# A change to a kernel

A Trainium2 kernel in Tile for eight cores. Each change is traced through the code before it is run; then its result is given, and at the end why.

## The inputs

From the reference program:

~~~python
D_MODEL = 1024
BATCH = 1
SEQ = 2048
DEPTH = 1
CHUNK = 64
N_MIXERS = 4
HEAD_DIM = 64
MIX_WIDTH = D_MODEL
MEM_LEN = 256
X_HEADS = 4
X_WIDTH = X_HEADS * HEAD_DIM
BRANCH_WIDTH = MIX_WIDTH + X_WIDTH
SG_BLOCK = 128
SG_GROUPS = 8
SG_GROUP_CH = MIX_WIDTH // SG_GROUPS
SWA_WINDOW = 128
SWA_Q_HEADS = MIX_WIDTH // HEAD_DIM
SWA_KV_HEADS = 2
SWA_GROUP = SWA_Q_HEADS // SWA_KV_HEADS
WINDOW_CHUNKS = SWA_WINDOW // CHUNK
BAND = (WINDOW_CHUNKS + 1) * CHUNK
REL_BUCKETS = 32
REL_MAX_DIST = 128
CONV_WIDTH = 31
SHORT_CONV_WIDTH = 3
D_FF = -(-8 * D_MODEL // (3 * 256)) * 256
DEEPNORM_ALPHA = (2 * DEPTH) ** 0.25
DEEPNORM_BETA = (8 * DEPTH) ** -0.25
LN_EPS = 1e-5
NEG_INF = -1e30
N_PER_TYPE = tuple(len(range(m, DEPTH, N_MIXERS)) for m in range(N_MIXERS))
kernel_name = 'hybrid_chunk_causal_interleaved_trunk'
_first_inputs = setup_float32
_narrow_inputs = setup_float32
~~~

The reference program's inputs, by name, type and shape, before any split over the cores:

~~~text
x: bfloat16 [1, 2048, 1024]
mem: bfloat16 [1, 256, 1024]
a_w_in: bfloat16 [1, 1024, 2304]
a_v_ln_g: bfloat16 [1, 1024]
a_v_ln_b: bfloat16 [1, 1024]
a_w_s: bfloat16 [1, 8, 128, 128]
a_b_s: bfloat16 [1, 8, 128]
b_w_in: bfloat16 [0, 1024, 1536]
b_sinks: bfloat16 [0, 16]
rel_bias: bfloat16 [32, 16]
c_w_in: bfloat16 [0, 1024, 2304]
c_conv_w: bfloat16 [0, 31, 1024]
c_conv_b: bfloat16 [0, 1024]
c_ln_g: bfloat16 [0, 1024]
c_ln_b: bfloat16 [0, 1024]
d_w_in: bfloat16 [0, 1024, 3328]
d_conv_w: bfloat16 [0, 3, 1024]
w_mem_kv: bfloat16 [1, 1024, 512]
w_o: bfloat16 [1, 1280, 1024]
ln1_g: bfloat16 [1, 1024]
ln1_b: bfloat16 [1, 1024]
ffn_w_in: bfloat16 [1, 1024, 5632]
ffn_w_down: bfloat16 [1, 2816, 1024]
ln2_g: bfloat16 [1, 1024]
ln2_b: bfloat16 [1, 1024]
~~~

## The kernel

This version passes the check below.

~~~python
from contextlib import ExitStack
import concourse.bass as bass
import concourse.tile as tile
from concourse import mybir
from concourse.libnrt import PhysicalAddress, logical_to_physical_core_id
from concourse.masks import make_identity
from concourse.replica_groups import get_dma_mask_from_physical
F32 = mybir.dt.float32
F32R = mybir.dt.float32r
BF16 = mybir.dt.bfloat16
AF = mybir.ActivationFunctionType
OP = mybir.AluOpType
AX = mybir.AxisListType
P = 128
ALPHA = 2.0 ** 0.25
EPS = 1e-5
GROUPS = [list(range(8))]
KT = 8
NF = 22
DFF = 2816
J0 = 4
NWARM = 5
PIECES = [(0, 64), (64, 64), (128, 32), (160, 32), (192, 32), (224, 32)]
def input_shard_spec():
    return {
        "x": (None, ("core_a", "core_b", "hbm"), None),
        "mem": (None, "core_a", None),
        "a_w_s": (None, ("core_a", "core_b", "hbm"), None, None),
        "a_b_s": (None, ("core_a", "core_b", "hbm"), None),
        "a_v_ln_b": (None, ("core_a", "core_b", "hbm")),
        "w_mem_kv": (None, None, ("core_b", "hbm")),
    }
def kernel(tc, ins, outs):
    nc = tc.nc
    out = outs[0]
    x, mem = ins["x"], ins["mem"]
    w_in = ins["a_w_in"][0].rearrange("(k p) n -> p k n", p=P)
    w_kv = ins["w_mem_kv"][0].rearrange("(p k) n -> p k n", p=P)
    w_o = ins["w_o"][0].rearrange("(k p) n -> p k n", p=P)
    w_f = ins["ffn_w_in"][0].rearrange("(k p) n -> p k n", p=P)
    w_d = ins["ffn_w_down"][0].rearrange("(k p) n -> p k n", p=P)
    with (
        tc.tile_pool(name="const", bufs=1) as cp,
        tc.tile_pool(name="act", bufs=1) as ap,
        tc.tile_pool(name="tmp", bufs=2) as tp,
        tc.tile_pool(name="wts", bufs=14) as wp,
        tc.tile_pool(name="mm", bufs=4, space=bass.MemoryType.PSUM) as pp,
        tc.tile_pool(name="acc", bufs=4, space=bass.MemoryType.PSUM) as pacc,
        tc.manual_schedule(),
    ):
        def wslot(name):
            return wp.tile([P, KT, 256], BF16, name=name, tag="w")
        def ps(shape, dt=F32, name="ps"):
            return pp.tile(shape, dt, name=name, tag="mm")
        def pa(shape, dt=F32, name="pa"):
            return pacc.tile(shape, dt, name=name, tag="acc")
        ident = cp.tile([P, P], BF16, name="ident")
        make_identity(nc, ident[:])
        ones = cp.tile([P, 512], BF16, name="ones")
        nc.vector.memset(ones[:], 1.0)
        mhalf = cp.tile([P, 1], F32, name="mhalf")
        nc.vector.memset(mhalf[:], -0.5)
        eps = cp.tile([P, 1], F32, name="eps")
        nc.vector.memset(eps[:], EPS)
        wmine = ap.tile([P, 2, P], BF16, name="wmine")
        nc.vector.memset(wmine[64:128, 0, 0:64], 0.0)
        wg = ap.tile([P, 8, 2, P], BF16, name="wg")
        kvT = ap.tile([P, P], F32, name="kvT")
        kvg = ap.tile([P, 8, P], F32, name="kvg")
        exchange = ExitStack()
        xc = exchange.enter_context(tc.collective(replica_groups=GROUPS, shared_outs=[wg[:], kvg[:]], sems=2))
        scr = cp.tile([P, 1], F32, name="scr")
        def preload(func):
            nc.scalar.activation(out=scr[:], in_=eps[:], func=func)
        def load_in(c, parts=1, mid=None, gate=False):
            w = wslot(f"win{c}")
            n = KT // parts
            if gate:
                nc.gpsimd.memset(w[0:1, 0, 0:1], 0.0)
            for i in range(parts):
                if i == 1 and mid is not None:
                    mid()
                nc.sync.dma_start(out=w[:, i * n:(i + 1) * n, :], in_=w_in[:, i * n:(i + 1) * n, c * 256:(c + 1) * 256])
            return lambda k: w[:, k, :]
        x_sb = [ap.tile([P, 1024], BF16, name=f"x{t}") for t in range(2)]
        mem_sb = ap.tile([P, 1024], BF16, name="mem_sb")
        wkv_sb = ap.tile([P, KT, P], BF16, name="wkv_sb")
        ws_sb = ap.tile([P, P], BF16, name="ws_sb")
        vgb = cp.tile([P, P], BF16, name="vgb")
        lhs2 = cp.tile([P, P], BF16, name="lhs2")
        rhs2 = cp.tile([P, P], BF16, name="rhs2")
        nc.vector.memset(lhs2[:], 1.0)
        nc.vector.memset(rhs2[:], 0.0)
        nc.gpsimd.memset(vgb[:], 0.0)
        bc = {nm: cp.tile([P, 1024], BF16, name=nm + "_bc") for nm in ("ln1_g", "ln1_b")}
        bp = {(nm, w): cp.tile([P, w], BF16, name=f"{nm}_bp{w}") for nm in ("ln2_g", "ln2_b") for w in (512, 256)}
        def load_bc(nm):
            nc.sync.dma_start(out=bc[nm][:], in_=ins[nm][0:1, :].to_broadcast([P, 1024]))
        preload(AF.Gelu_apprx_tanh)
        def small_loads():
            nc.sync.dma_start(out=lhs2[0:1, :], in_=ins["a_v_ln_b"][0:1, :])
            nc.sync.dma_start(out=rhs2[1:2, :], in_=ins["a_b_s"][0])
        win = {}
        for t in range(2):
            nc.sync.dma_start(out=x_sb[t][:], in_=x[0, t * P:(t + 1) * P, :])
        win[4] = load_in(4, 2, lambda: nc.sync.dma_start(out=ws_sb[:], in_=ins["a_w_s"][0, 0]))
        win[5] = load_in(5, 2, small_loads)
        win[6] = load_in(6, 2, lambda: nc.sync.dma_start(out=mem_sb[:], in_=mem[0]))
        nc.sync.dma_start(out=wkv_sb[:], in_=w_kv)
        win[7] = load_in(7)
        warm = ps([P, 512], name="warm")
        for _ in range(NWARM):
            nc.tensor.matmul(warm[:], ones[:, 0:P], ones[:], start=True, stop=True)
        def transpose_rows(src, dst, cols):
            n = src.shape[0]
            for h in range(2):
                tps = ps([P, 4, n], BF16, name="tps")
                for k in range(4):
                    nc.tensor.transpose(tps[:, k, :], src[:, 4 * h + k, :], ident[0:n, 0:n])
                if h == 0:
                    nc.vector.tensor_copy(dst[h][:, :, cols], tps[:])
                else:
                    nc.scalar.copy(dst[h][:, :, cols], tps[:])
        def pair_tile(shape, name):
            return [ap.tile(shape, BF16, name=f"{name}{h}") for h in range(2)]
        def rstd_pool(mv):
            ve = tp.tile([P, 1], F32, name="ve", tag="ve")
            nc.gpsimd.tensor_scalar(out=ve[:], in0=mv[:, 1:2], scalar1=EPS, scalar2=None, op0=OP.add)
            rs = tp.tile([P, 1], F32, name="rs", tag="rs")
            nc.gpsimd.tensor_tensor(out=rs[:], in0=ve[:], in1=mhalf[:], op=OP.pow)
            return rs
        def aggr(st):
            mv = tp.tile([P, 2], F32, name="mv", tag="mv")
            nc.vector.bn_aggr(out=mv[:], in_=st[:].rearrange("p a b -> p (a b)"))
            return mv
        xT = pair_tile([P, 4, 256], "xT")
        z = [ap.tile([P, 1024], F32, name=f"z{t}", tag=f"ze{t}") for t in range(2)]
        def xTs(k, s):
            return xT[k // 4][:, k % 4, s]
        def rows(t):
            return slice(t * P, (t + 1) * P)
        def v_mm(pv, c, t, ks):
            for k in ks:
                nc.tensor.matmul(pv[:], xTs(k, rows(t)), win[4 + c](k), start=(k == 0), stop=(k == KT - 1))
        def v_gelu(pv, c, t):
            nc.scalar.activation(out=z[t][:, c * 256:(c + 1) * 256], in_=pv[:], func=AF.Gelu_apprx_tanh)
        def v_chunk(c, mid=None):
            pvs = [pa([P, 256], name="pv") for _ in range(2)]
            for ks in (range(0, 4), range(4, 8)) if c < 3 else (range(8),):
                for t in range(2):
                    v_mm(pvs[t], c, t, ks)
                if ks[-1] == 3 and mid is not None:
                    mid()
            for t in range(2):
                v_gelu(pvs[t], c, t)
        for t in range(2):
            transpose_rows(x_sb[t][:].rearrange("p (k c) -> p k c", k=KT), xT, rows(t))
        vcol = cp.tile([P, 24], F32, name="vcol")
        def group_weights():
            wps = ps([P, P], BF16, name="wps")
            nc.tensor.transpose(wps[:], ws_sb[:], ident[:])
            nc.vector.tensor_copy(wmine[0:64, 0, :], wps[0:64, :])
            nc.vector.tensor_copy(wmine[64:128, 0, 64:128], wps[64:128, 64:128])
        v_chunk(0, group_weights)
        prow = ps([P, P], name="prow")
        nc.tensor.matmul(prow[:], ones[:, 0:P], wmine[:, 0, :], start=True, stop=True)
        nc.vector.tensor_copy(rhs2[0:1, :], prow[0:1, :])
        def group_bias():
            pbias = ps([P, P], name="pbias")
            nc.tensor.matmul(pbias[:], lhs2[:], rhs2[:], start=True, stop=True)
            nc.vector.tensor_copy(wmine[:, 1, :], pbias[:])
        v_chunk(1, group_bias)
        inc = xc.remote_dma_broadcast_einops(wg[:].rearrange("p r a i -> p r (a i)"), wmine[:].rearrange("p a i -> p (a i)"), remote_sem=xc.sems[0], repeat="R p f -> S p R f")
        xc.wait_inc(xc.sems[0], inc, acquire=[wg[:]])
        memT = pair_tile([P, 4, P], "memT")
        win[8] = load_in(8)
        win[0] = load_in(0)
        for i, nm in enumerate(("a_v_ln_g", "ln1_g", "ln1_b")):
            nc.sync.dma_start(out=vgb[8 * i:8 * i + 8, :], in_=ins[nm][0].rearrange("(g c) -> g c", c=P))
        win[1] = load_in(1)
        stv = [tp.tile([P, 2, 6], F32, name=f"stv{t}", tag=f"stv{t}") for t in range(2)]
        for t in range(2):
            nc.vector.bn_stats(out=stv[t][:, 0, :], in_=z[t][:, 0:512])
        v_chunk(2, lambda: transpose_rows(mem_sb[:].rearrange("p (c k) -> p k c", k=KT), memT, slice(0, P)))
        pkv = ps([P, P], name="pkv")
        for k in range(KT):
            nc.tensor.matmul(pkv[:], wkv_sb[:, k, :], memT[k // 4][:, k % 4, :], start=(k == 0), stop=(k == KT - 1))
        nc.vector.tensor_copy(kvT[:], pkv[:])
        inc = xc.remote_dma_broadcast_einops(kvg[:], kvT[:], remote_sem=xc.sems[1], repeat="R p f -> S p R f")
        xc.wait_inc(xc.sems[1], inc, acquire=[kvg[:]])
        exchange.close()
        win[2] = load_in(2, gate=True)
        win[3] = load_in(3)
        wo = []
        def load_wo(c):
            w = wslot(f"wo{c}")
            v = w[:].rearrange("p a b -> p (a b)").rearrange("p (a b) -> p a b", a=2)
            nc.sync.dma_start(out=v, in_=w_o[:, 2 * c:2 * c + 2, :])
            wo.append(v)
        load_wo(0)
        load_wo(1)
        v_chunk(3)
        zn = [ap.tile([P, 1024], BF16, name=f"zn{t}") for t in range(2)]
        mvs, rss = [], []
        for t in range(2):
            nc.vector.bn_stats(out=stv[t][:, 1, :], in_=z[t][:, 512:1024])
            mvs.append(aggr(stv[t]))
            rss.append(rstd_pool(mvs[t]))
        qT = ap.tile([P, 2, 256], F32R, name="qT")
        pq = ps([P, 2, 256], name="pq")
        for j in range(2):
            for k in range(KT):
                nc.tensor.matmul(pq[:, j, :], win[8](k)[:, j * P:(j + 1) * P], xTs(k, slice(0, 256)), start=(k == 0), stop=(k == KT - 1))
        for t in range(2):
            nc.vector.tensor_scalar(out=zn[t][:], in0=z[t][:], scalar1=mvs[t][:, 0:1], scalar2=rss[t][:], op0=OP.subtract, op1=OP.mult)
        nc.vector.tensor_scalar(out=qT[:], in0=pq[:], scalar1=0.125, scalar2=None, op0=OP.mult)
        uT = [ap.tile([P, 2, 256], BF16, name=f"uT{c}") for c in range(4)]
        br = [ap.tile([P, 2, 256], BF16, name=f"br{c}") for c in range(4)]
        bra = [ap.tile([P, 2, P], BF16, name=f"bra{t}") for t in range(2)]
        def u_mm(c, halves=(0, 1), pu=None):
            if pu is None:
                pu = pa([P, 2, 256], name="pu")
            for s in halves:
                for k in range(KT):
                    nc.tensor.matmul(pu[:, s, :], win[c](k)[:, s * P:(s + 1) * P], xTs(k, slice(0, 256)), start=(k == 0), stop=(k == KT - 1))
            return pu
        def u_gelu(c, pu):
            nc.scalar.activation(out=uT[c][:], in_=pu[:], func=AF.Gelu_apprx_tanh)
        def mix_mm(c):
            psv = ps([P, 2, 256], name="psv")
            for s in range(2):
                g = 2 * c + s
                for t in range(2):
                    nc.tensor.matmul(psv[:, s, rows(t)], zn[t][:, g * P:(g + 1) * P], wg[:, g, 0, :], start=True, stop=True)
            return psv
        def mix_scale(c, psv):
            mt = tp.tile([P, 2, 256], F32, name="mt", tag="mt")
            for s in range(2):
                g = 2 * c + s
                nc.vector.scalar_tensor_tensor(out=mt[:, s, :].rearrange("p (a i) -> p a i", a=2), in0=psv[:, s, :].rearrange("p (a i) -> p a i", a=2), scalar=vcol[:, g:g + 1], in1=wg[:, g, 1:2, :].to_broadcast([P, 2, P]), op0=OP.mult, op1=OP.add)
            return mt
        def mix_gate(c, mt, eng):
            eng.tensor_tensor(out=br[c][:], in0=mt[:], in1=uT[c][:], op=OP.mult)
        def mix_dve(c, psv):
            mix_gate(c, mix_scale(c, psv), nc.gpsimd)
        kT = ap.tile([P, 2, 2, P], F32R, name="kT")
        vT = ap.tile([P, 2, 2, P], BF16, name="vT")
        kvg_v = kvg[:].rearrange("p (a c) m -> p c a m", a=2)
        e = [ap.tile([P, 4, 256], F32, name=f"e{t}", tag=f"ze{t}") for t in range(2)]
        p = [ap.tile([P, 4, 256], BF16, name=f"p{t}") for t in range(2)]
        sm = [tp.tile([P, 4], F32, name=f"sm{t}", tag=f"sm{t}") for t in range(2)]
        nmx = [tp.tile([P, 4], F32, name=f"nmx{t}", tag=f"nmx{t}") for t in range(2)]
        def scores(t):
            pscs = [ps([P, 2, 256], name="psc") for _ in range(2)]
            for j in range(2):
                for par in range(2):
                    b0 = 64 * par
                    nc.tensor.matmul(pscs[par][:, j, :], qT[b0:b0 + 64, j, rows(t)], kT[b0:b0 + 64, j].rearrange("p a m -> p (a m)"), start=True, stop=True)
            return pscs
        def score_max(t, pscs):
            for par in range(2):
                nc.vector.reduce_max(out=nmx[t][:, 2 * par:2 * par + 2], in_=pscs[par][:], axis=AX.X, negate=True)
        def exps(t, pscs):
            for par in range(2):
                for j in range(2):
                    i = 2 * par + j
                    nc.scalar.activation(out=e[t][:, i, :], in_=pscs[par][:, j, :], func=AF.Exp, bias=nmx[t][:, i:i + 1], accum_out=sm[t][:, i:i + 1])
        def softmax_norm(t):
            ri = tp.tile([P, 4], F32, name="ri", tag="ri")
            nc.vector.reciprocal(out=ri[:], in_=sm[t][:])
            for i in range(4):
                nc.vector.tensor_scalar(out=p[t][:, i, :], in0=e[t][:, i, :], scalar1=ri[:, i:i + 1], scalar2=None, op0=OP.mult)
        pT = [ap.tile([P, 8, P], BF16, name=f"pT{t}") for t in range(2)]
        V = ap.tile([P, 4, P], BF16, name="V")
        def p_transpose(t):
            nc.sync.dma_start_transpose(out=pT[t][:], in_=p[t][:].rearrange("p a m -> p (a m)"))
        def attn_out(t):
            pat = ps([P, 2, P], name="pat")
            for j in range(2):
                for mc in range(2):
                    for par in range(2):
                        nc.tensor.matmul(pat[64 * par:64 * par + 64, j, :], V[:, 2 * j + mc, 64 * par:64 * par + 64], pT[t][:, 4 * par + 2 * j + mc, :], start=(mc == 0), stop=(mc == 1))
            if t == 0:
                nc.vector.tensor_copy(bra[t][:], pat[:])
            else:
                nc.scalar.copy(bra[t][:], pat[:])
        pus = {}
        pus[0] = u_mm(0)
        u_gelu(0, pus[0])
        pcol = ps([P, P], BF16, name="pcol")
        nc.tensor.transpose(pcol[:], vgb[:], ident[:])
        nc.vector.tensor_copy(vcol[:], pcol[:, 0:24])
        nc.scalar.copy(kT[:], kvg_v[:, 0:2])
        for c in range(2):
            psv = mix_mm(c)
            if c == 0:
                mix_dve(0, psv)
        pus[1] = u_mm(1)
        u_gelu(1, pus[1])
        preload(AF.Exp)
        mix_dve(1, psv)
        scs = [scores(t) for t in range(2)]
        for t in range(2):
            score_max(t, scs[t])
            exps(t, scs[t])
        pus[2] = u_mm(2)
        nc.gpsimd.tensor_copy(vT[:], kvg_v[:, 2:4])
        nc.sync.dma_start_transpose(out=V[:], in_=vT[:].rearrange("p j a m -> p (j a m)"))
        load_wo(2)
        softmax_norm(0)
        p_transpose(0)
        load_wo(3)
        load_wo(4)
        u_gelu(2, pus[2])
        pus[3] = u_mm(3)
        u_gelu(3, pus[3])
        psv2 = mix_mm(2)
        psv3 = mix_mm(3)
        mt2 = mix_scale(2, psv2)
        softmax_norm(1)
        p_transpose(1)
        mix_gate(2, mt2, nc.vector)
        wf = {}
        def load_wf(cs):
            for c in cs:
                for half in range(2):
                    w = wslot(f"wf{c}_{half}")
                    nc.sync.dma_start(out=w[:], in_=w_f[:, :, half * DFF + c * 256: half * DFF + (c + 1) * 256])
                    wf[c, half] = w
        load_wf(range(4))
        ya = [[None, None], [None, None]]
        KORD = list(range(10))
        def wo_mm(t, hh, ks):
            if ya[t][hh] is None:
                ya[t][hh] = pa([P, 512], name=f"ya{t}{hh}")
            for kt in ks:
                l = br[kt // 2][:, kt % 2, rows(t)] if kt < 8 else bra[t][:, kt - 8, :]
                nc.tensor.matmul(ya[t][hh][:], l, wo[kt // 2][:, kt % 2, hh * 512:(hh + 1) * 512], start=(kt == KORD[0]), stop=(kt == KORD[-1]))
        mix_dve(3, psv3)
        preload(AF.Silu)
        l1col = vcol[:, 8:24]
        x1T = pair_tile([P, 4, 256], "x1T")
        n1 = [[ap.tile([P, 512], BF16, name=f"n1_{t}{hh}", tag=[f"memT{hh}", f"uT{hh}"][t])[:] for hh in range(2)] for t in range(2)]
        r2 = [ap.tile([P, 1024], F32, name=f"r2_{t}", tag=f"ze{t}") for t in range(2)]
        def ytile(hh):
            return tp.tile([P, 512], F32, name="y", tag=f"y{hh}")
        st1 = [tp.tile([P, 2, 6], F32, name=f"st1_{t}", tag=f"st1_{t}") for t in range(2)]
        y1 = [[ytile(hh) for hh in range(2)] for t in range(2)]
        ln1mv = [None, None]
        def halves(hh):
            return slice(hh * 512, (hh + 1) * 512)
        def ln1_half(t, hh):
            nc.vector.scalar_tensor_tensor(out=y1[t][hh][:], in0=x_sb[t][:, halves(hh)], scalar=ALPHA, in1=ya[t][hh][:], op0=OP.mult, op1=OP.add)
            nc.vector.bn_stats(out=st1[t][:, hh, :], in_=y1[t][hh][:])
            if hh == 1:
                mv = aggr(st1[t])
                ln1mv[t] = (mv, rstd_pool(mv))
        def ln1_apply(t):
            mv, rs = ln1mv[t]
            for hh in range(2):
                nc.vector.tensor_scalar(out=n1[t][hh], in0=y1[t][hh][:], scalar1=mv[:, 0:1], scalar2=rs[:], op0=OP.subtract, op1=OP.mult)
        def x1_scale(t, hh, src):
            for k in range(4):
                o_ = x1T[hh][:, k, rows(t)]
                kk = 4 * hh + k
                if hh == 0:
                    nc.vector.tensor_scalar(out=o_, in0=src[:, k, :], scalar1=l1col[:, kk:kk + 1], scalar2=l1col[:, 8 + kk:9 + kk], op0=OP.mult, op1=OP.add)
                else:
                    nc.scalar.activation(out=o_, in_=src[:, k, :], func=AF.Identity, scale=l1col[:, kk:kk + 1], bias=l1col[:, 8 + kk:9 + kk])
        def x1_transpose(t, hh):
            tps = ps([P, 4, P], BF16, name="tps1")
            for k in range(4):
                nc.tensor.transpose(tps[:, k, :], n1[t][hh][:, k * P:(k + 1) * P], ident[:])
            x1_scale(t, hh, tps)
        def residual(t):
            for hh in range(2):
                nc.gpsimd.tensor_tensor(out=r2[t][:, halves(hh)], in0=n1[t][hh], in1=bc["ln1_g"][:, halves(hh)], op=OP.mult)
            nc.gpsimd.tensor_tensor(out=r2[t][:], in0=r2[t][:], in1=bc["ln1_b"][:], op=OP.add)
        hT = ap.tile([P, NF, 256], BF16, name="hT")
        FK = range(KT)
        def ffn_in(f, c0, n):
            c, s = f // 2, f % 2
            pf = ps([P, 2, n], name="pf")
            for half in range(2):
                for k in FK:
                    nc.tensor.matmul(pf[:, half, :], wf[c, half][:, k, s * P:(s + 1) * P], x1T[k // 4][:, k % 4, c0:c0 + n], start=(k == 0), stop=(k == KT - 1))
            sl = tp.tile([P, n], F32, name="sl", tag="sl")
            nc.scalar.activation(out=sl[:], in_=pf[:, 0, :], func=AF.Silu)
            nc.vector.tensor_tensor(out=hT[:, f, c0:c0 + n], in0=sl[:], in1=pf[:, 1, :], op=OP.mult)
        wo_mm(0, 0, KORD[:4])
        wo_mm(0, 1, KORD[:4])
        wo_mm(1, 0, KORD[:4])
        wo_mm(1, 1, KORD[:2])
        wo_mm(0, 0, KORD[4:6])
        wo_mm(0, 1, KORD[4:6])
        attn_out(0)
        wo_mm(0, 0, KORD[6:])
        ln1_half(0, 0)
        wo_mm(0, 1, KORD[6:])
        ln1_half(0, 1)
        wo_mm(1, 0, KORD[4:8])
        attn_out(1)
        wo_mm(1, 0, KORD[8:])
        ln1_half(1, 0)
        wo_mm(1, 1, KORD[2:7])
        ln1_apply(0)
        x1_transpose(0, 0)
        wo_mm(1, 1, KORD[7:8])
        x1_transpose(0, 1)
        wo_mm(1, 1, KORD[8:])
        ln1_half(1, 1)
        ffn_in(0, 0, P)
        ln1_apply(1)
        load_bc("ln1_g")
        load_bc("ln1_b")
        load_wf(range(4, 11))
        wd = []
        for c in range(11):
            w = wslot(f"wd{c}")
            v = w[:].rearrange("p a b -> p (a b)").rearrange("p (a b) -> p a b", a=2)
            nc.sync.dma_start(out=v, in_=w_d[:, 2 * c:2 * c + 2, :])
            wd.append(v)
        for (nm, w), tile_ in bp.items():
            n = P * w // 1024
            for i in range(1024 // w):
                nc.sync.dma_start(out=tile_[n * i:n * i + n, :], in_=ins[nm][0:1, w * i:w * i + w].to_broadcast([n, w]))
        for f in range(1, J0):
            ffn_in(f, 0, P)
        for hh in range(2):
            x1_transpose(1, hh)
        residual(0)
        residual(1)
        def width(j):
            return 1024 * PIECES[j][1] // P
        NRP = len(PIECES) - 2
        r2p = [ap.tile([P, width(j)], F32, name=f"r2p{j}") for j in range(NRP)]
        sel = cp.tile([P, 2, 32], BF16, name="sel")
        nc.gpsimd.memset(sel[:], 0.0)
        for i in range(4):
            nc.gpsimd.tensor_copy(sel[32 * i:32 * i + 32, i // 2, :], ident[32 * i:32 * i + 32, 32 * i:32 * i + 32])
        rh = ap.tile([P, 1024], BF16, name="rh", tag="zn0")
        rl = ap.tile([P, 1024], BF16, name="rl", tag="zn1")
        rpe = ap.tile([P, 1024], BF16, name="rpe")
        last = slice(64, P)
        nc.gpsimd.tensor_scalar(out=r2[1][last, :], in0=r2[1][last, :], scalar1=ALPHA, scalar2=None, op0=OP.mult)
        nc.gpsimd.tensor_copy(rh[last, :], r2[1][last, :])
        nc.gpsimd.tensor_tensor(out=rl[last, :], in0=r2[1][last, :], in1=rh[last, :], op=OP.subtract)
        for i in range(2):
            src = slice(64 + 32 * i, 96 + 32 * i)
            nc.gpsimd.tensor_copy(rpe[64 * i:64 * i + 32, :], rh[src, :])
            nc.gpsimd.tensor_copy(rpe[64 * i + 32:64 * i + 64, :], rl[src, :])
        def move_residual(j):
            r0, n = PIECES[j]
            w = width(j)
            for i in range(P // n):
                nc.scalar.dma_start(out=r2p[j][n * i:n * i + n, :], in_=r2[r0 // P][r0 % P:r0 % P + n, w * i:w * i + w])
        for f in range(J0):
            ffn_in(f, P, P)
        for f in range(J0, NF):
            ffn_in(f, 0, 256)
            if 10 <= f < 10 + NRP:
                move_residual(f - 10)
        preload(AF.Sqrt)
        ev = [ap.tile([P, 8, width(j)], BF16, name=f"ev{j}") for j in range(len(PIECES))]
        def out_view(j, i):
            r0, n = PIECES[j]
            w = width(j)
            return out[0].rearrange("(r q) d -> q r d", r=8)[r0:r0 + n, :, w * i:w * i + w]
        def rstd_act(mv):
            sd = tp.tile([P, 1], F32, name="sd", tag="sd")
            nc.scalar.activation(out=sd[:], in_=mv[:, 1:2], func=AF.Sqrt, bias=eps[:])
            rs = tp.tile([P, 1], F32, name="rs2", tag="rs2")
            nc.vector.reciprocal(out=rs[:], in_=sd[:])
            return rs
        def down_piece(j):
            r0, n = PIECES[j]
            w = width(j)
            nt = P // n
            yd = pa([P, w], name="yd")
            if j >= NRP:
                for i in range(nt):
                    nc.tensor.matmul(yd[n * i:n * i + n, :], sel[:, j - NRP, :], rpe[:, w * i:w * i + w], start=True, stop=False)
            for f in range(NF):
                for i in range(nt):
                    nc.tensor.matmul(yd[n * i:n * i + n, :], hT[:, f, r0:r0 + n], wd[f // 2][:, f % 2, w * i:w * i + w], start=(f == 0 and j < NRP), stop=(f == NF - 1))
            y = tp.tile([P, w], F32, name="yp", tag="yp")
            src = yd
            if j < NRP:
                nc.vector.scalar_tensor_tensor(out=y[:], in0=r2p[j][:], scalar=ALPHA, in1=yd[:], op0=OP.mult, op1=OP.add)
                src = y
            sx = tp.tile([P, nt, 6], F32, name="sx", tag=f"sx{nt}")
            nc.vector.bn_stats(out=sx[:, 0, :], in_=src[:])
            for i in range(2):
                nc.vector.tensor_copy(sx[64 * i:64 * i + 64, 1, :], sx[64 - 64 * i:P - 64 * i, 0, :])
            if nt == 4:
                for i in range(4):
                    o_ = 32 * (i ^ 1)
                    nc.vector.tensor_copy(sx[32 * i:32 * i + 32, 2:4, :], sx[o_:o_ + 32, 0:2, :])
            mv = aggr(sx)
            nc.vector.scalar_tensor_tensor(out=y[:], in0=src[:], scalar=mv[:, 0:1], in1=bp["ln2_g", w][:], op0=OP.subtract, op1=OP.mult)
            rs = rstd_act(mv)
            nc.vector.scalar_tensor_tensor(out=ev[j][:, 0, :], in0=y[:], scalar=rs[:], in1=bp["ln2_b", w][:], op0=OP.mult, op1=OP.add)
        with tc.collective(replica_groups=GROUPS, shared_outs=[b[:] for b in ev], sems=len(PIECES)) as cc:
            for j in range(len(PIECES)):
                down_piece(j)
            for arm in tc.SwitchCoreId([mybir.EngineType.Pool, mybir.EngineType.SP], n=256):
                r = arm.logical % 8
                base = arm.logical - r
                dst = PhysicalAddress.from_phys(logical_to_physical_core_id(base, arm.node_id_4), node_id=arm.node_id_4)
                if r == 0:
                    n = 0
                    for q in range(1, 8):
                        src = logical_to_physical_core_id(base + q, arm.node_id_4)
                        n += get_dma_mask_from_physical(src, dst.phys).bit_count()
                    cc.wait_entry_barrier(synchronizes=[])
                    for j, (r0, nr) in enumerate(PIECES):
                        cc.wait_inc(cc.sems[j], n, acquire=[ev[j][:]])
                        for i in range(P // nr):
                            nc.sync.dma_start(out=out_view(j, i), in_=ev[j][nr * i:nr * i + nr])
                else:
                    for j in range(len(PIECES)):
                        cc.remote_dma(ev[j][:, r, :], ev[j][:, 0, :], remote_sem=cc.sems[j], pid=dst.pnc, routing_id=dst.rid,
                                      dma_engine_mask=get_dma_mask_from_physical(arm.pa.phys, dst.phys))
~~~

## The check

Each version is built for the chip and then run in the instruction-level simulator with its race detector on. The run must end, and the outputs must be finite and agree with the reference within bounds. A version can fail by a data race, a semaphore race, a deadlock, NaN or inf, wrong values, a read of memory that it has not written, or a refusal by the build. The simulator fills memory that was never written with NaN and refuses most reads of bytes that still belong to an earlier tile. Tile gives a tile its slot at its first write; tiles of one tag take their slots in the order in which the code first writes them, while other ready work may be reordered; a deadlock over slots is found when the kernel is built.

## Change 1, to the kernel above

~~~diff
--- before.py
+++ after.py
@@ -124,10 +124,8 @@
         def pair_tile(shape, name):
             return [ap.tile(shape, BF16, name=f"{name}{h}") for h in range(2)]
         def rstd_pool(mv):
-            ve = tp.tile([P, 1], F32, name="ve", tag="ve")
-            nc.gpsimd.tensor_scalar(out=ve[:], in0=mv[:, 1:2], scalar1=EPS, scalar2=None, op0=OP.add)
             rs = tp.tile([P, 1], F32, name="rs", tag="rs")
-            nc.gpsimd.tensor_tensor(out=rs[:], in0=ve[:], in1=mhalf[:], op=OP.pow)
+            nc.gpsimd.tensor_scalar(out=rs[:], in0=mv[:, 1:2], scalar1=EPS, scalar2=-0.5, op0=OP.add, op1=OP.pow)
             return rs
         def aggr(st):
             mv = tp.tile([P, 2], F32, name="mv", tag="mv")
@@ -349,12 +347,16 @@
         ln1mv = [None, None]
         def halves(hh):
             return slice(hh * 512, (hh + 1) * 512)
-        def ln1_half(t, hh):
+        def ln1_add(t, hh):
             nc.vector.scalar_tensor_tensor(out=y1[t][hh][:], in0=x_sb[t][:, halves(hh)], scalar=ALPHA, in1=ya[t][hh][:], op0=OP.mult, op1=OP.add)
+        def ln1_stats(t, hh):
             nc.vector.bn_stats(out=st1[t][:, hh, :], in_=y1[t][hh][:])
             if hh == 1:
                 mv = aggr(st1[t])
                 ln1mv[t] = (mv, rstd_pool(mv))
+        def ln1_half(t, hh):
+            ln1_add(t, hh)
+            ln1_stats(t, hh)
         def ln1_apply(t):
             mv, rs = ln1mv[t]
             for hh in range(2):
@@ -398,12 +400,12 @@
         ln1_half(0, 0)
         wo_mm(0, 1, KORD[6:])
         ln1_half(0, 1)
-        wo_mm(1, 0, KORD[4:8])
         attn_out(1)
-        wo_mm(1, 0, KORD[8:])
-        ln1_half(1, 0)
+        wo_mm(1, 0, KORD[4:])
+        ln1_add(1, 0)
         wo_mm(1, 1, KORD[2:7])
         ln1_apply(0)
+        ln1_stats(1, 0)
         x1_transpose(0, 0)
         wo_mm(1, 1, KORD[7:8])
         x1_transpose(0, 1)
~~~

### Trace

1. The diff, in order.
- `rstd_pool`: the tile `ve` (pool `tmp`, tag "ve") goes, and so does the `tensor_tensor` with `mhalf`. One Pool `tensor_scalar` writes `rs` [128,1] F32 from `mv[:, 1:2]` with immediates EPS and -0.5, ops add then pow. Callers: twice for the v norm, twice for ln1.
- `ln1_half` is split into `ln1_add` (reads a `ya` bank, writes `y1`) and `ln1_stats` (writes `st1`, and for hh 1 `mv` and `rs`). `ln1_half` calls both.
- Call site: `wo_mm(1, 0, KORD[4:8])` before `attn_out(1)` and `wo_mm(1, 0, KORD[8:])` after it become one `wo_mm(1, 0, KORD[4:])` after it. `ln1_half(1, 0)` becomes `ln1_add(1, 0)`, with `ln1_stats(1, 0)` placed after `ln1_apply(0)`.

2. Operands of the fused instruction. `rs` and `mv` are both from `tp`, which is SBUF, so the rule that GpSimd has no PSUM access is not touched. The input is [128,1] F32, the output [128,1] F32, both starting at partition 0. Are two immediates with two ops a legal form? `ln1_apply` uses `op0=OP.subtract, op1=OP.mult` on Vector, so the form carries two ops; on Pool the kernel issued `tensor_scalar` with an immediate add, and `OP.pow` in `tensor_tensor`. The pair add/pow in one Pool `tensor_scalar` is not printed elsewhere. The Trainium skill does not say which ALU ops Pool takes in that form, and no printed line refuses it. This stays as residual risk.

3. Value of the fused instruction. Before: (var + 1e-5), stored as F32, then raised to the memset value -0.5. Now: (in0 op0 scalar1) op1 scalar2, which is (var + 1e-5)^(-0.5). Operand order matters for pow: the running value is the base, as with `subtract` in `ln1_apply`, where in0 minus the scalar is wanted. A reversed order would need a reverse flag, which is absent. Variance from `bn_aggr` is at least about 0, so the base is positive and no NaN arises. For var 1, rs is 0.999995.

4. Ordering of the fused instruction. `mv` is written by Vector (`bn_aggr`) and read by Pool; Tile tracks the pair through the tile's access history. The old Pool-to-Pool dependency through `ve` disappears together with its reader, so no remaining reader loses a wait. The result `rs` is read by Vector as `scalar2=rss[t][:]` or `scalar2=rs[:]`, a tracked cross-engine dependency as before.

5. `mhalf`: still allocated and memset, now never read. Nothing else names it. A tile written once and not read leaves its own slot in a bufs=1 pool and blocks nobody. Removing tag "ve" frees space.

6. Slots of tags "rs" and "mv", two each. First writes: v t=0 in slot 0, v t=1 in slot 1, ln1 t=0 in slot 0, ln1 t=1 in slot 1. Third use: does it find a free slot? Its predecessor's last reader is the `zn[0]` `tensor_scalar`, long before in Vector's order. Fourth: `ln1_stats(1, 1)` inside `ln1_half(1, 1)`; the predecessor was read for `zn[1]`. The fifth `mv` is in `down_piece(0)`, after `ln1_apply(0)` and `ln1_apply(1)`. The order in which these tiles are first written is unchanged, because `ln1_stats(1, 0)` has hh 0 and creates neither.

7. The split PE work. For `ya[1][0]`: KORD[:4] has kt 0..3 with start at 0; then attn_out(1); then kt 4..9 with stop at 9. Are all ten terms present once? 0-3, 4-9: yes. For `ya[1][1]`: [:2] gives 0,1; [2:7] gives 2..6; [7:8] gives 7; [8:] gives 8,9. Complete. The diff leaves `wo_mm(0, ...)` alone: 0-3, 4-5, 6-9.

8. Accumulation across `attn_out(1)`. Its `start=True` matmuls clear written-bits in the bank of `pat`, which is a `mm` tile; `ya` tiles are `acc` tiles in other banks, since PSUM tiles are padded to a bank. The open group in `ya[1][0]` keeps its bits. It was also open across `attn_out(0)` before.

9. Inputs of the delayed matmuls. kt 4,5 read `br[2]`, written by `mix_gate(2, mt2, nc.vector)`; kt 6,7 read `br[3]`, written by `mix_dve(3, psv3)` on Pool; kt 8,9 read `bra[1]`, written by `nc.scalar.copy(bra[t][:], pat[:])`. All are written earlier in the code, and later reading cannot uncover unwritten bytes.

10. Could PE now be caught in a cycle? `attn_out(1)` needs `pT[1]` from `p_transpose(1)`, `V`, and a `mm` slot. The slot's earlier holders are the psc, psv and `pat` of t=0 tiles, whose readers are Vector and Scalar instructions issued earlier. Does one of those wait on `ya[1][0]`? Its only Vector reader is `ln1_add(1, 0)`, which comes after them. `wo_mm(1, 0, KORD[4:])` then waits for Scalar's copy, which waits only for `pat`. No cycle.

11. Vector order now: `ln1_half(0, 0)`, `ln1_half(0, 1)`, `ln1_add(1, 0)`, `ln1_apply(0)`, `ln1_stats(1, 0)`, x1 scaling, `ln1_half(1, 1)`. `ln1_apply(0)` waits for Pool's `rs` of t=0. Pool has in front of it `mix_gate` for c=3, which needs `mix_scale(3)` on Vector, earlier, and `uT[3]` from Scalar, earlier. No Pool work waits on a later Vector instruction.

12. `y1` slots: tag "y0" takes y1[0][0] and y1[1][0], "y1" takes y1[0][1] and y1[1][1], two slots each, so all four live at once without reuse. `ln1_add(1, 0)` writing before `ln1_apply(0)` reads y1[0][0] uses the other slot. It also did so before the change.

13. `st1[1]`: `ln1_stats(1, 0)` writes `st1[1][:, 0, :]` from y1[1][0], written by `ln1_add(1, 0)`. `ln1_half(1, 1)` writes index 1 and then runs `aggr(st1[1])`. Both halves are filled before the read. Its tag "st1_1" has one tile, so the later first write disturbs no queue.

14. `n1[0]` tiles use tags memT0 and memT1. Their earlier holders `memT` were last read by the pkv matmuls, issued far earlier, and `ln1_apply(0)` keeps its place after them. `n1[1]` takes uT0/uT1, last read by the gates of c 0 and 1; unaffected.

15. PSUM banks: `ln1_add(1, 0)` reads `ya[1][0]` while PE runs `wo_mm(1, 1, KORD[2:7])` in a different bank. The `acc` slots are next requested by `yd`, after all four `ya` readers.

16. Weighing. The reordering keeps every term, producer and slot order. The riskiest new access is the Pool `tensor_scalar` with op1 pow; its operands are SBUF F32 and the formula equals the old one, and its dependency on `mv` is tracked through `mv[:, 1:2]`. What remains open is whether Pool accepts this op pair. The forecast is that the version passes.

Verdict before the run: it passes the check (chance of passing: 90 in 100).

### Result

The version was refused by the build.

~~~text
AssertionError: tensor_scalar on nc.gpsimd: op0=add and op1=pow must each be one of bypass, add, subtract, mult, max, min, is_equal, is_gt, is_ge, is_le, is_lt, the Pool engine's TENSOR_SCALAR op set (neuron-cc: NCC_IXCG966 "Instruction engine check failed (Pool)"; a bit-vector op pair is a Vector-engine-only form there, NCC_IBIR766). not_equal and the bit-vector ops run on nc.vector.tensor_scalar; divide, pow, mod and abs_max on neither engine's tensor_scalar
~~~

## Trying a fix

Steps 2 and 16 left open whether Pool accepts the pair. The message settles it: on nc.gpsimd, op0=add is in the listed set and op1=pow is not, and pow runs on neither engine's tensor_scalar. A repair must return the power to Pool's tensor_tensor with mhalf, as before the change, keeping the add in tensor_scalar.

~~~diff
--- before.py
+++ after.py
@@ -126,5 +126,6 @@
         def rstd_pool(mv):
             rs = tp.tile([P, 1], F32, name="rs", tag="rs")
-            nc.gpsimd.tensor_scalar(out=rs[:], in0=mv[:, 1:2], scalar1=EPS, scalar2=-0.5, op0=OP.add, op1=OP.pow)
+            nc.gpsimd.tensor_scalar(out=rs[:], in0=mv[:, 1:2], scalar1=EPS, scalar2=None, op0=OP.add)
+            nc.gpsimd.tensor_tensor(out=rs[:], in0=rs[:], in1=mhalf[:], op=OP.pow)
             return rs
         def aggr(st):
~~~

Both instructions then take forms that the passing kernel used, an add with one immediate and a tensor_tensor pow. The power is written in place over the same [128,1] elements of rs, so tag "ve" stays removed and each Q7 core reads only its own partitions. mhalf is read again. The new risks are the in-place operand and a fault in the reordered ln1 code that the build refusal hid; the slots and accumulation groups there stay complete. Chance of passing: 92 in 100.

The patched version passed the check.

The run confirms that the split power, written in place in `rs`, builds and passes together with the reordered ln1 code; the patched version was not run on a chip. The patch cures the fault, keeping the reordering and the removal of `ve` and giving up the single instruction. "A repair must return the power to Pool's tensor_tensor with mhalf" is too strong: `rstd_act` computes the same quantity, up to rounding, with `AF.Sqrt` and `nc.vector.reciprocal`.

## Why change 1 failed

The op set belongs to the instruction on its engine, and the build tests each op of the instruction against it. The rule is in the message, not in the kernel's code. Before the change these lines were protected because the Pool `tensor_scalar` carried the add alone, and the power was a Pool `tensor_tensor` whose exponent came from the tile `mhalf`.

On a chip. The build refuses this version, so no program exists and nothing reaches a chip.

The trace in hindsight. Step 2 is where the forecast went wrong. It asked the right question, "Are two immediates with two ops a legal form?", and named the exact pair, but closed it with "no printed line refuses it" and kept it as "residual risk". The absence of a refusal was weighed almost as permission, at 90 in 100.

The printed code held a warning. The old `rstd_pool` spent a tile `ve`, a constant tile `mhalf` filled with -0.5 and a second Pool instruction on a power with a constant exponent, a detour that a legal immediate form would make pointless. In the kernel before the change every printed Pool `tensor_scalar` uses add or mult, and `OP.pow` appears only in `tensor_tensor`. This pointed to the limit without proving it.

Step 3 worked out the value of an instruction that the build does not accept. Steps 7 and 12, on the accumulation terms and the slots of `y1`, hold, and the patched version passed with the moved matmuls and the split of `ln1_half` in place.

To carry over. When a change fuses two instructions into one, check each ALU op against the op set of that instruction on that engine: pow accepted in Pool's `tensor_tensor` says nothing about Pool's `tensor_scalar`. A constant tile such as `mhalf`, kept where an immediate would seem to do, is a reason to lower the forecast until the op set is known.
